# A change to a kernel

A Trainium2 kernel in Tile. Each change is traced through the code before it is run; then its result is given, and at the end why.

## The inputs

From the reference program:

~~~python
D_MODEL = 1024
BATCH = 1
SEQ = 256
DEPTH = 2
CTX_LEN = 256
GRID_W = 64
EPS = 1e-6
ROPE_BASE = 10000.0
BLOCK = 128
A_HEADS = 4
A_QK = 32
A_V = 2 * A_QK
A_W = A_HEADS * A_V
B_HEADS = 6
B_KV = 2
B_HD = 64
WINDOW = 128
B_W = B_HEADS * B_HD
C_HEADS = 4
C_DK = 48
C_DV = 96
C_GATE_RANK = 16
C_GATE_NORM = 16.0
C_CHUNK = 64
C_W = C_HEADS * C_DV
MIX_W = A_W + B_W + C_W
A_QK_W = A_HEADS * 2 * A_QK
B_KV_W = B_KV * B_HD
C_QK_W = C_HEADS * C_DK
IN_SIZES = (A_QK_W, A_QK_W, A_W, B_W, B_KV_W, B_KV_W, C_QK_W, C_QK_W, C_W, C_W, 2 * C_GATE_RANK)
IN_W = 2 * A_QK_W + A_W + B_W + 2 * B_KV_W + 2 * C_QK_W + 2 * C_W + 2 * C_GATE_RANK
D_FF = 2816
N_EXPERTS = 8
TOP_K = 2
D_FF_EXPERT = 3584
kernel_name = 'hybrid_diffattn_swa_gla_moe_prefix_trunk'
_drawn_inputs = setup_inputs
def setup_inputs(seed: int = 0) -> dict:
    key = jax.random.key(seed)
    ks = jax.random.split(key, 26)
    f32 = jnp.float32
    n_dense = (DEPTH + 1) // 2
    n_moe = DEPTH // 2
    def nrm(k, shape, fan_in, gain=1.0):
        return jax.random.normal(k, shape, f32) * (gain * fan_in ** -0.5)
    def gain(k, shape):
        return 1.0 + 0.05 * jax.random.normal(k, shape, f32)
    return {
        'x': jax.random.normal(ks[0], (BATCH, SEQ, D_MODEL), f32),
        'c': jax.random.normal(ks[1], (BATCH, D_MODEL), f32),
        'ctx': jax.random.normal(ks[2], (BATCH, CTX_LEN, D_MODEL), f32),
        'c_ctx': jax.random.normal(ks[3], (D_MODEL,), f32),
        'norm1_g': gain(ks[4], (DEPTH, D_MODEL)),
        'norm2_g': gain(ks[5], (DEPTH, D_MODEL)),
        'ada_w': nrm(ks[6], (DEPTH, D_MODEL, 6 * D_MODEL), D_MODEL, 0.5),
        'ada_b': 0.02 * jax.random.normal(ks[7], (DEPTH, 6 * D_MODEL), f32),
        'w_in': nrm(ks[8], (DEPTH, D_MODEL, IN_W), D_MODEL),
        'w_out': nrm(ks[9], (DEPTH, MIX_W, D_MODEL), MIX_W),
        'a_lambda': 0.1 * jax.random.normal(ks[10], (DEPTH, 4, A_QK), f32),
        'a_norm_g': gain(ks[11], (DEPTH, A_V)),
        'b_sink': jax.random.normal(ks[12], (DEPTH, B_HEADS), f32),
        'c_gate_w2': nrm(ks[13], (DEPTH, 2, C_GATE_RANK, C_HEADS * C_DK), C_GATE_RANK),
        'c_gate_b': 1.0 + 0.1 * jax.random.normal(ks[14], (DEPTH, 2, C_HEADS * C_DK), f32),
        'c_norm_g': gain(ks[15], (DEPTH, C_DV)),
        'ffn_w_gate': nrm(ks[16], (n_dense, D_MODEL, D_FF), D_MODEL),
        'ffn_w_up': nrm(ks[17], (n_dense, D_MODEL, D_FF), D_MODEL),
        'ffn_w_down': nrm(ks[18], (n_dense, D_FF, D_MODEL), D_FF),
        'moe_router': nrm(ks[19], (n_moe, D_MODEL, N_EXPERTS), D_MODEL),
        'moe_w_gate': nrm(ks[20], (n_moe, N_EXPERTS, D_MODEL, D_FF_EXPERT), D_MODEL),
        'moe_w_up': nrm(ks[21], (n_moe, N_EXPERTS, D_MODEL, D_FF_EXPERT), D_MODEL),
        'moe_w_down': nrm(ks[22], (n_moe, N_EXPERTS, D_FF_EXPERT, D_MODEL), D_FF_EXPERT),
        'final_g': gain(ks[23], (D_MODEL,)),
    }
def setup_inputs(seed=0):
    import zlib
    import numpy as np
    out = dict(_drawn_inputs(seed))
    spreads = {}
    factors = {'a_lambda': 4.475, 'a_norm_g': 4.74, 'b_sink': 8.0, 'c_gate_b': 5.132, 'c_norm_g': 5.649}
    for name, (base, spread) in spreads.items():
        noise = np.random.default_rng([zlib.crc32(name.encode()), seed]).standard_normal(out[name].shape)
        drawn = base * np.exp(spread * noise) if base else spread * noise
        out[name] = jnp.asarray(drawn.astype(out[name].dtype))
    for name, factor in factors.items():
        out[name] = (out[name] * factor).astype(out[name].dtype)
    return out
~~~

## The kernel

This version passes the check below. Parts that the changes do not touch are left out, as marked.

~~~python
import itertools
import math
from contextlib import ExitStack
import numpy as np
import concourse.bass as bass
import concourse.tile as tile
from concourse import mybir
from concourse._compat import with_exitstack
F32 = mybir.dt.float32
F32R = mybir.dt.float32r
BF = mybir.dt.bfloat16
I32 = mybir.dt.int32
U32 = mybir.dt.uint32
AF = mybir.ActivationFunctionType
OP = mybir.AluOpType
# ... lines 16 to 18 left out
KD = 8
TOK = 512
DFF = 2816
NE = 8
FE = 3584
# ... lines 24 to 76 left out
class Plan:
# ... lines 78 to 82 left out
    def add(self, engine, us, f, after=(), rank=0.0, take=(), give=(), order=()):
        after = [a for a in after if a is not None] + [self.last[n] for n in order if n in self.last]
# ... lines 85 to 93 left out
    def run(self):
        ends, clock, order = {}, {}, []
# ... lines 96 to 102 left out
        while ready:
            best = None
            for i, t in ready.items():
                engine, us, f, after, rank, take, give = self.ops[i]
# ... lines 107 to 119 left out
            engine, us, f, after, rank, take, give = self.ops[i]
# ... lines 121 to 143 left out
def trunk(ctx: ExitStack, tc: tile.TileContext, A, out, dbg=None):
# ... lines 145 to 150 left out
    ring = ctx.enter_context(tc.tile_pool(name="ring", bufs=1))
# ... lines 152 to 154 left out
    k2 = phase.enter_context(tc.tile_pool(name="k2", bufs=1))
    def P2(nm="big"):
        return ps.tile([128, 2, 512], F32, name=nm, tag="big", bufs=2)
    def P1(shape=(128, 512), nm="sm"):
        return ps.tile(list(shape), F32, name=nm, tag="sm", bufs=4)
    def KT(shape=(128, 512), dt=F32, nm="t"):
        return longs.tile(list(shape), dt, name=nm, tag="long", bufs=24)
    def K2(shape=(128, 512), dt=F32, nm="t"):
        return k2.tile(list(shape), dt, name=nm, tag="work", bufs=10)
# ... lines 164 to 176 left out
    tt = nc.vector.tensor_tensor
    ts = nc.vector.tensor_scalar
    stt = nc.vector.scalar_tensor_tensor
    mm = nc.tensor.matmul
# ... lines 181 to 192 left out
    ident = C("ident")
# ... lines 194 to 199 left out
        return ring.tile([128, 2048], F32, name="raw", tag="raw", bufs=2)[:, :nk * cols].rearrange("p (k f) -> p k f", k=nk)
    def rsqrt_steps(get, scale, nm):
        w = []
        def begin():
            dst, src = get()
# ... lines 205 to 217 left out
    def rsqrt(dst, src, scale, nm, between=None):
# ... lines 219 to 234 left out
    def start():
# ... lines 236 to 249 left out
        def turned(i, h):
            w[i, h] = P1(nm="xtp")
            for k in range(4):
                nc.tensor.transpose(w[i, h][:, k * 128:(k + 1) * 128], w["x"][:, i, (h * 4 + k) * 128:(h * 4 + k + 1) * 128], ident)
# ... lines 254 to 295 left out
    def rsqrt_ops(get, scale, nm, after, rank, give=()):
# ... lines 297 to 300 left out
    def parts(make, n, after, rank, take=(), give=(), order=()):
# ... lines 302 to 311 left out
    class Weights:
        def __init__(self, load, us, nk, n, rank, views, pieces=None, rings=("hi", "lo"), after=(), load_rank=None):
# ... lines 314 to 317 left out
            for k in range(nk):
# ... lines 319 to 324 left out
                first = h if k == 0 else first
# ... lines 326 to 331 left out
    def ada(l, b0, nb, rings, rank, after=()):
        w = {"raw": []}
        n = nb * 128
        per = KD // len(rings)
# ... lines 336 to 345 left out
        def products(i):
# ... lines 347 to 354 left out
        def turned():
            w["pt"] = P1((128, nb, 4, 32), nm="adat")
            for m in range(nb):
                nc.tensor.transpose(w["pt"][:, m].rearrange("p g c -> p (g c)"), w["rows"][:, m * 128:(m + 1) * 128], ident)
        def sums():
            o = mods[l][:, b0:b0 + nb, :]
            nc.vector.tensor_reduce(o, w["pt"][:, :, :, 0:2].rearrange("p m g s -> p m s g"), axis=AX.X, op=OP.add)
# ... lines 362 to 377 left out
    def split(dst_hi, dst_lo, src, pieces=1):
# ... lines 379 to 384 left out
    def squares(k, t0, t1, after, rank, place=None):
        n = t1 - t0
        if k == 0:
            def first():
# ... lines 389 to 452 left out
    def norm_mod(l, sec_sc, g, sec_sh, after, rank, lead=None):
        a = consts.tile([128, KD, 2], F32, name=f"a{sec_sc}_{l}")
        t, tiles, shared = {}, {}, {}
# ... lines 456 to 461 left out
        def places():
            for x in ("hi", "lo"):
                t[x] = k16.tile([128, KD, 512], F32R, name="h" + x, tag="b16", bufs=2)
        one = len(after) == 1
        last = None
        for half, before in enumerate(after):
# ... lines 468 to 476 left out
            if half == 0:
                first = add("none", 0.0, places, [b], rank, ["b16", "b16"])
# ... lines 479 to 490 left out
        hi = ring.tile([128, 2048], F32R, name="whi", tag="hi", bufs=2)[:, :n].rearrange("p (k f) -> p k f", k=shape[1])
# ... lines 492 to 496 left out
        raw = wraw(4, cols)
# ... lines 498 to 504 left out
        mm(o, lh, rh, start=start, stop=False)
        mm(o, lh, rl, start=False, stop=False)
        mm(o, ll, rh, start=False, stop=stop)
    def gated(l, kk, p, halves):
        for half in halves:
            s = slice(half * 256, half * 256 + 256)
            stt(xT[:, kk, s], p[:, s], mods[l][:, 16 + kk, 1 - half:2 - half], xT[:, kk, s], op0=OP.mult, op1=OP.add)
# ... lines 512 to 555 left out
    def new_hl():
        wh = ring.tile([128, 2048], F32R, name="whi", tag="hi", bufs=2)
        wl = ring.tile([128, 2048], F32R, name="wlo", tag="lo", bufs=2)
        return wh, wl
    def accumulators(kinds):
# ... lines 561 to 569 left out
        take, give, mate, first = [], [], [], False
        for j, x in enumerate(kinds):
            first = x == "big" and not first
# ... lines 573 to 576 left out
    def group(weights, n_out, one, us, rank, take, korder=False, needs=lambda j, kk: ()):
        last, base = {}, 0
        for w in weights:
            todo = [(j, k) for j in range(n_out) for k in range(len(w.ready))]
# ... lines 581 to 595 left out
    def group_halves(weights, starts, one, ranks, take, tiles):
        last = {}
        rows = [(w, k) for w in weights for k in range(len(w.ready))]
        for half in range(2):
            for kk, (w, k) in enumerate(rows):
                todo = [j for j, t0 in enumerate(starts) if t0 < half * 256 + 256]
# ... lines 602 to 614 left out
    def weights_C(l, hk, rank, load_rank=None):
        def pieces(w, k):
            wh, wl = [v[:, k].rearrange("p (a b) -> p a b", a=8) for v in w.w]
# ... lines 618 to 642 left out
    def mixing(l, base, t, tiles, wC, started=None):
# ... lines 644 to 646 left out
        src = A["w_in"][l]
# ... lines 648 to 658 left out
        def dmajor(ws, outs, rank, korder=False):
# ... lines 660 to 664 left out
            ends = group(ws, len(outs), one, lambda j: 0.0013 * (TOK - outs[j][3]), rank, take, korder,
# ... lines 666 to 668 left out
        def tmajor(ws, nm, ts_, fin, rank):
# ... lines 670 to 675 left out
            ends = group(ws, len(ts_), one, lambda j: 0.49, rank, take, False, lambda j, kk: of_tile(kk))
# ... lines 677 to 713 left out
        def prepC(i, rank, after=()):
# ... lines 715 to 794 left out
        def step(dr, i, rank, first=False, update=True):
# ... lines 796 to 830 left out
        def outC(i, have, rank):
# ... lines 832 to 870 left out
            def turned():
                w["tp"] = P1((128, 3, 128), nm="tpC")
                tf = w["t"].rearrange("p h f -> p (h f)")
                for j in range(3):
                    nc.tensor.transpose(w["tp"][:, j, :], tf[:, j * 128:(j + 1) * 128], ident)
# ... lines 876 to 887 left out
        def groupC(rank):
            def places():
                for j in range(2):
                    mix["C", j] = k2.tile([128, 3, 512], F32R, name="mixC", tag="mixC", bufs=2)
                G["S"] = k2.tile([128, 2, 2, 96], F32, name="stC", tag="stC", bufs=1)
# ... lines 893 to 935 left out
        def high_low(o, src_, q0_, n, after, rank, give=()):
            return parts(lambda: [(*[v[:, q0_:] for v in o()], src_()[:, q0_:])], n, after, rank, ["long", "work"], give)[1]
        def new_keys(nm):
            def places():
                keys[nm] = KT(dt=F32R, nm="thi"), K2(dt=F32R, nm="tlo")
                return keys[nm]
# ... lines 942 to 969 left out
        def scores(o, b, g, qs, k, nk, more=False):
# ... lines 971 to 992 left out
        def unit(qt, i, S, S_us, after, rank, highest_, scale, final):
            nk = 256 if qt < 2 else 512
# ... lines 995 to 1007 left out
        def unitA(tq, qt, hh, first, i, rank):
# ... lines 1009 to 1018 left out
            def difference():
                e, nk = u["e"], u["nk"]
# ... lines 1021 to 1081 left out
        def finA(tq, rank):
# ... lines 1083 to 1099 left out
            def spread():
                w["pr"] = P1(nm="rbA")
                for i, qt in enumerate(qts):
                    for j in range(2):
                        mm(w["pr"][64 * j:64 * j + 64, qt * 128:(qt + 1) * 128], w["r"][:, i, j:j + 1].to_broadcast([128, 64]),
                           ident, start=True, stop=True)
# ... lines 1106 to 1108 left out
            def places():
                mix["A", tq] = KT(dt=F32R, nm="thi"), K2(dt=F32R, nm="tlo")
                return mix["A", tq]
# ... lines 1112 to 1119 left out
        def out_C(m, rank, have):
            def load():
                outs[m // 2] = k2.tile([128, 3, 256], F32, name="oCw", tag="sp", bufs=2)
# ... lines 1123 to 1127 left out
            def products(k):
# ... lines 1129 to 1141 left out
        outs = {}
        R = base
# ... lines 1144 to 1178 left out
        R = base + 600
# ... lines 1180 to 1184 left out
        units = []
# ... lines 1186 to 1204 left out
    def out_proj(l, base, mix, done, end, squares_place=None):
        last = l == 1
        q0 = 256 if last else 0
        src = A["w_out"][l]
# ... lines 1209 to 1227 left out
        R = base + 5200
# ... lines 1229 to 1233 left out
        for c in range(2):
            R = base + 5200 + 100 * c
            halves = [slice(q0, TOK)] if last or c == 0 else [slice(0, 256), slice(256, TOK)]
            for h, s in enumerate(halves):
                packed = len(halves) == 2
                at, take, give, mate = accumulators(["sm"] * 2 if packed else ["sm"] * 4 if last and c == 1 else ["big"] * 4)
                ends = {}
                order = [(m, g) for m in range(4) for g in range(2)]
                if packed and h == 1:
                    order = [(m, g) for x in range(2) for g in range(2) for m in (x, x + 2)]
                pe = None
                for m, g in order:
                    def product(m=m, g=g, c=c, s=s, at=at, packed=packed):
                        p = at(m // 2)[:, m % 2 * 256:m % 2 * 256 + 256] if packed else at(m)[:, s]
                        w = wB[c] if g else wA
                        ms = m * 128 if g else c * 512 + m * 128
                        for k, x in enumerate(groups[g]):
                            ph, pl_ = mix[x]
                            mm3(p, w.w[0][:, k, ms:ms + 128], w.w[1][:, k, ms:ms + 128], ph[:, s], pl_[:, s], g + k == 0, g * k == 2)
# ... lines 1253 to 1282 left out
    def ffn(base, t, tiles, first_rank):
# ... lines 1284 to 1292 left out
        for g in range(2):
            f0 = g * 1408
            H = []
            ready = []
            for ci, (c0, cn) in enumerate(((0, 512), (512, 512), (1024, 384))):
                R = base + 1000 * g + 100 * ci
                n = cn // 128
                gu = []
                for i, w_ in enumerate((wg, wu)):
                    if (g, ci, i) == (0, 0, 0):
# ... lines 1303 to 1315 left out
                        ends = group_halves(ws, [0] * 4, one, (R, R + 1), take, tiles)
                    else:
                        ws = weights(w_, [(f0 + c0, cn)], R + 10 * i)
                        at, take, give, mate = accumulators((["sm"] * 4 if (g, ci, i) == (0, 0, 1) else ["big", "big", "sm", "sm"])[:n])
                        ends, prev = {}, None
                        for hk in range(2):
                            for m in range(n):
# ... lines 1323 to 1327 left out
                                prev = ends[m] = add("PE", 2.6, lambda w=ws[hk], m=m, hk=hk, at=at: chunk_product(w, m, hk, at),
                                                     after, R + 10 * i, take[m] if new else (), ws[hk].rings if end else (),
                                                     ["big"] if new and "big" in take[m] else ())
                    read += list(ends.values())
                    gu.append((at, give, ends))
                (at_g, give_g, ends_g), (at_u, give_u, ends_u) = gu
                prev = [None, None]
                for m in range(n):
                    w = {}
                    def gate(m=m, w=w, at=at_g):
                        w["sg"] = K2(nm="fsg")
                        act(w["sg"], at(m), AF.Silu)
                    def make(w=w):
                        w["h"] = KT(dt=F32R, nm="fhh"), KT(dt=F32R, nm="fhl")
                        return [(*w["h"], w["sg"])]
                    a = silu = prev[0] = add("ACT", 0.52, gate, [ends_g[m], prev[0]], R + 12, ["work"], give_g[m])
                    a = prev[1] = add("DVE", 0.62, lambda m=m, w=w, at=at_u: tt(w["sg"], w["sg"], at(m), op=OP.mult),
                                      [a, ends_u[m], prev[1]], R + 12, (), give_u[m])
                    ready.append(parts(make, 512, [a], R + 12, ["long", "long"], ["work"])[1])
                    H.append(w)
                for x in range(2):
                    if fill:
                        ada(*fill.pop(0), ["mixC", "mixC"], R + 12 + x, read[-1:])
# ... lines 1351 to 1354 left out
            for c in range(2):
                R = base + 1000 * g + 400 + 100 * c
# ... lines 1357 to 1360 left out
                for h, s in enumerate([slice(0, 256), slice(256, TOK)] if final else [slice(0, TOK)]):
                    at, take, give, mate = accumulators(["sm"] * 2 if final else ["big", "big", "sm", "sm"])
                    prev, ends, pe = {}, {}, None
                    order = [(i, m) for m in range(4) for i in range(3)] if final else [(i, m) for i in range(3) for m in range(4)]
                    if final and h == 1:
                        order = [(i, m) for x in range(2) for i in range(3) for m in (x, x + 2)]
                    for i, m in order:
                        def product(i=i, m=m, w=ws[i], at=at, s=s, final=final, H=H, k0=k0s[i]):
                            p = at(m // 2)[:, m % 2 * 256:m % 2 * 256 + 256] if final else at(m)
                            ms = slice(m * 128, m * 128 + 128)
                            for k in range(len(w.ready)):
                                hh, hl = H[k0 + k]["h"]
                                mm3(p, w.w[0][:, k, ms], w.w[1][:, k, ms], hh[:, s], hl[:, s], i + k == 0,
                                    i == 2 and k == len(w.ready) - 1)
                        kn = len(ws[i].ready)
                        after = [*ws[i].ready, *ready[k0s[i]:k0s[i] + kn], ends.get(m)]
                        new = m not in ends
                        tk = (take[m // 2] if m % 2 == 0 else ()) if final else take[m]
                        finish = m == 3 and (h == 1 or not final)
                        after.append(pe)
                        pe = ends[m] = prev[i, m] = add("PE", 0.0013 * (s.stop - s.start) * kn, product, after, R + h * 50,
                                                   tk if new else (), ws[i].rings if finish else (),
                                                   ["big"] if new and "big" in tk else ())
                    used += list(ends.values())
                    before = None
                    for m in range(4):
                        kk = c * 4 + m
                        def onto(m=m, kk=kk, at=at, final=final, h=h):
                            for x in ((h,) if final else range(2)):
                                v = slice(x * 256, x * 256 + 256)
# ... lines 1391 to 1393 left out
                        e = ends[m // 2 * 2 + 1 if final else mate[m]]
                        before = add("DVE", 0.0016 * (s.stop - s.start), onto, [ends[m], e, before, mod[0, 40 + kk]], R + 3, (), gv)
                        if g == 1:
                            q = squares(kk, s.start, s.stop, [before, silu], R + 4)
                            for x in range(2):
                                if s.start < x * 256 + 256 and s.stop > x * 256:
                                    sums[x].append(q)
                if fill:
                    ada(*fill.pop(0), ["mixC", "mixC"], R + 12, read[-1:])
# ... lines 1403 to 1406 left out
    before = [have_x[0]]
    wC = []
    for k in range(0, KD, 2):
        before = ada(0, k, 2, ["long"] * 4, k - 10, before)
        before = ada(0, 8 + k, 2, ["long"] * 4, k - 9, before)
        if k % 4 == 0:
            wC.append(weights_C(0, k // 4, 0.005 + k / 100, k - 9))
    t, tiles = norm_mod(0, 1, g1g[0], 0, [have_x], 0)
    mix, done, end = mixing(0, 0, t, tiles, wC)
    sums = out_proj(0, 0, mix, done, end)
    t, tiles = norm_mod(0, 4, g2g[0], 3, sums, 52, 49)
    sums = ffn(6000, t, tiles, 52.005)
    t, tiles = norm_mod(1, 1, g1g[1], 0, sums, 7505, 7502)
    wC = [weights_C(1, hk, 7505.005 + 0.04 * hk, 8100) for hk in range(2)]
    outs = [("qC", 0, 0, 0), ("kC", 0, 256, 0), ("kC", 1, 384, 0), ("qC", 1, 128, 256)]
    at, take, give, mate = accumulators(["big"] * 4)
    def first_products(j, kk, w, k, s):
        o = outs[j][2]
        mm3(at(j)[:, s], w.w[0][:, k, o:o + 128], w.w[1][:, k, o:o + 128], t["hi"][:, kk, s], t["lo"][:, kk, s],
            kk == 0, kk == KD - 1)
    ends = group_halves(wC, [o[3] for o in outs], first_products, (8110, 8111), take, tiles)
# ... lines 1428 to 1434 stand in the diff
        return n < len(todo) and todo[n][1] == 0 and todo[n][0] % 2 == 0
    def expert(e):
        return [A[n][0, bass.ds(e, 1)].rearrange("o d f -> (o d) f") for n in wnames]
    def parts_in(w, c, j):
        return [w[j][hk * 512:(hk + 1) * 512, c * 512:c * 512 + 512] for hk in range(2)]
# ... lines 1440 to 1473 stand in the diff
        return ring.tile([128, 2048], F32, name="mraw", tag="raw", bufs=2).rearrange("p (k f) -> p k f", k=4)
    places = []
    splits = [0]
    parts = {}
    def new_parts():
        n = splits[0] % 3
        splits[0] += 1
        t = [mo.tile([128, 2048], F32R, name="mhi", tag="hi", bufs=1) if n == 2 else
# ... lines 1482 to 1488 left out
    def prepare(i, hi=(0, 2), lo=(0, 2), n=2):
        if i >= len(slots):
            return
        if i not in parts:
            parts[i] = new_parts()
        raw, c = home[i], 4 // n
        for j in range(n):
            for k in range(c * j, c * j + c, 1 if isinstance(raw, list) else c):
                v = slice(k, k + (1 if isinstance(raw, list) else c))
                h, l = [t[:, v] for t in parts[i]]
                w = raw[k][:, None] if isinstance(raw, list) else raw[:, v]
                if j in range(*hi):
                    copy_act(h, w)
                if j in range(*lo):
# ... lines 1503 to 1509 stand in the diff
        places.extend([t[:, 0], t[:, 1]])
    def early(i):
        if i in (5, 6):
            load([KT(nm="early") for _ in range(4)], i)
            return
        if i > 3:
            places.append(ring_raw())
        load(places[i] if i < 4 else places[-1], i)
    R = 15400
# ... lines 1519 to 1525 left out
    for j in range(4):
        x = add("ACT", 0.52, lambda j=j: prepare(0, (j, j + 1), (0, 0), 4), [x, *done["w_out"].ready], R + j, ["hi", "lo"] if j == 0 else ())
        if j < 2:
            add("DVE", 0.6, lambda j=j: prepare(0, (4, 4), (j, j + 1), 4), [x], R + j)
    x = early_loads[1]
    for j in range(2):
        x = add("ACT", 0.52, lambda j=j: prepare(1, (j, j + 1), (0, 0), 4), [x, *done["w_out"].ready], R + 4 + j, ["hi", "lo"] if j == 0 else ())
    fgain = consts.tile([128, KD], F32)
    final = {}
    def final_load():
        final["r"] = K2((KD, 128), nm="prow")
        nc.sync.dma_start(out=final["r"], in_=A["final_g"].rearrange("(k p) -> k p", p=128))
    def final_turned():
        final["p"] = P1(nm="ppt")
        nc.tensor.transpose(final["p"][:, :KD], final["r"], ident[:KD, :KD])
    x = add("DMA", 0.45, final_load, [have_x[0]], 10300, ["work"])
    x = add("PE", 0.1, final_turned, [x], 10300, ["sm"], ["work"])
    add("DVE", 0.1, lambda: ts(fgain, final["p"][:, :KD], -0.5, None, op0=OP.mult), [x], 10300, (), ["sm"])
    by_hand = ctx.enter_context(ExitStack())
    by_hand.enter_context(tc.manual_schedule())
    plan.run()
    dump("xa1", xT)
    a2, a2_part = amul(1, 4, g2g[1], "a2_1")
    a2_part()
    phase.close()
    mo = ctx.enter_context(tc.tile_pool(name="moe", bufs=1))
    load(mo.tile([128, 4, 512], F32, name="more0"))
    sumsq["t"] = sumsq_last
    h2 = [KT(nm="h2").rearrange("p (k t c) -> p k t c", k=2, t=2) for _ in range(4)]
# ... lines 1555 to 1561 stand in the diff
    def eight(p, src):
        for k in range(KD):
            nc.tensor.transpose(p[:, k // 4, k % 4 * 128:k % 4 * 128 + 128], src(k), ident)
    def two(t):
        return t.rearrange("p (a b) -> p a b", a=2)
    fixed = {}
    def part_tile(nm, dt=F32):
        if nm in fixed:
            fixed[nm].append(fixed[nm].pop(0))
# ... lines 1571 to 1573 left out
    def tokens(t):
        px.append(P2("xtk"))
        eight(px[t], lambda k: xT[:, k, 256 + t * 128:384 + t * 128])
    def hidden_rows(t):
        ph.append(P2("h2t"))
        eight(ph[t], lambda k: h2[k // 2][:, k % 2, t])
        copy_act(two(thi[:, t, :]), ph[t])
    def hidden_low(t):
        tt(two(tlo[:, t, :]), ph[t], two(thi[:, t, :]), op=OP.subtract)
# ... lines 1583 to 1587 left out
    prepare(1, (2, 4), (0, 0), 4)
    prepare(0, (4, 4), (2, 3), 4)
    for t in range(2):
        tokens(t)
    def gap():
        residual(0)
        prepare(0, (4, 4), (3, 4), 4)
    rsqrt(*norm.for_root(), 1.0 / D, "nr", gap)
    norm.spread()
    prepare(1, (4, 4), (0, 1), 4)
    plT = P1((NE, 256), nm="lgp")
    for k in range(KD):
        norm.gained(k)
        norm.shifted(k, h2[k // 2][:, k % 2])
        mm(plT, rt[:, k, :], h2[k // 2][:, k % 2].rearrange("p t c -> p (t c)"), start=k == 0, stop=k == KD - 1)
    prepare(1, (4, 4), (1, 3), 4)
    lgT = KT(nm="lgT")[:NE, :256]
    nc.vector.tensor_copy(lgT, plT)
    pl = P1((128, 2, NE), nm="lgt")
    for t in range(2):
        nc.tensor.transpose(pl[:, t, :], lgT[:, t * 128:(t + 1) * 128], ident[:NE, :NE])
    residual(1)
    prepare(2, (0, 2), (0, 0), 4)
# ... lines 1611 to 1615 left out
    lg = mo.tile([128, 2, NE], F32, name="lg")
    nc.vector.tensor_copy(lg, pl)
    rank = mo.tile([128, 2, NE], F32, name="rank")
    cmp_, tie = [KT(nm=nm)[:, :128].rearrange("p (t a b) -> p t a b", t=2, a=NE) for nm in ("cmp", "tie")]
    elow = C("elow").bitcast(U32).rearrange("p (a b) -> p a b", a=NE)[:, None].to_broadcast([128, 2, NE, NE])
    own = lg[:, :, :, None].to_broadcast([128, 2, NE, NE])
    oth = lg[:, :, None, :].to_broadcast([128, 2, NE, NE])
    tt(cmp_, oth, own, op=OP.is_gt)
    tt(tie, oth, own, op=OP.is_ge)
    nc.vector.copy_predicated(cmp_, elow, tie)
    nc.vector.tensor_reduce(rank, cmp_, axis=AX.X, op=OP.add)
    selb = mo.tile([128, 2, NE], F32, name="selb")
    ts(selb, rank, 2.0, None, op0=OP.is_lt)
    ppos = P1((128, 2, NE), nm="ppos")
    mm(ppos[:, 0, :], C("before"), selb[:, 0, :], start=True, stop=True)
    mm(ppos[:, 1, :], C("before"), selb[:, 1, :], start=True, stop=False)
    mm(ppos[:, 1, :], onesq, selb[:, 0, :], start=False, stop=True)
    prepare(1, (4, 4), (3, 4), 4)
    pos = mo.tile([128, 2, NE], F32, name="pos")
    stt(pos, ppos, 1.0, selb, op0=OP.add, op1=OP.mult)
    OH = {}
    def one_hot(e0):
        OH[e0 // 2] = mo.tile([128, 2, 2, 128], F32R, name="OH", tag="OH", bufs=2)
        tt(OH[e0 // 2], C("iota")[:, None, None].to_broadcast([128, 2, 2, 128]),
           pos[:, :, e0:e0 + 2, None].to_broadcast([128, 2, 2, 128]), op=OP.is_equal)
    def gathering(oh, n):
        xh, xl = [[part_tile(nm, F32R)[:, :2 * n].rearrange("p (k s) -> p k s", k=2) for _ in range(4)] for nm in ("xh", "xl")]
        def piece(k, dst, src, copy):
            p = P1((128, 2, 256), nm="gth")[:, :, :n]
            for kk in range(2):
                for t in range(2):
                    mm(p[:, kk, :], src[:, t, (k + kk) * 128:(k + kk + 1) * 128], oh[t], start=t == 0, stop=t == 1)
            copy(dst[k // 2], p)
        return (xh, xl), [lambda k=k, v=v: piece(k, *v) for k in range(0, KD, 2)
# ... lines 1650 to 1653 left out
    prepare(2, (2, 4), (0, 0), 4)
    for t in range(2):
        hidden_low(t)
    sel = mo.tile([128, 2, 2, NE], F32, name="sel")
    tv = mo.tile([128, 2, 2], F32, name="tv")
    tmp = mo.tile([128, 2, 2, NE], F32, name="tmp")
    ex = mo.tile([128, 2, 2], F32, name="ex")
    comb = mo.tile([128, 2, NE], F32, name="comb")
# ... lines 1662 to 1664 left out
    def their_logits():
        for n in range(2):
            tt(tmp[:, n], sel[:, n], lg, op=OP.mult)
    def as_values():
        for n in range(2):
            nc.vector.tensor_reduce(tv[:, n, :], tmp[:, n], axis=AX.X, op=OP.add)
    def exponential():
        tt(ex[:, 1], tv[:, 1], tv[:, 0], op=OP.subtract)
# ... lines 1673 to 1680 left out
    combine = [lambda: ts(ex[:, 0], ex[:, 1], 1.0, None, op0=OP.add), lambda: nc.vector.reciprocal(ex[:, 0], ex[:, 0]),
               lambda: tt(ex[:, 1], ex[:, 1], ex[:, 0], op=OP.mult), lambda: combined(1), lambda: combined(0)]
    X = {}
    X[0], gather = pair(0)
    for f in gather[::2]:
        f()
    for f, g in zip(gather[1::2], (chosen, their_logits, as_values, exponential)):
        f()
        g()
    most = mo.tile([1, 1], mybir.dt.int32, name="most")
    def largest_count():
        pcnt = P1((1, NE), nm="pcnt")
        for t in range(2):
            mm(pcnt, ones, selb[:, t, :], start=t == 0, stop=t == 1)
        cmax = mo.tile([1, 1], F32, name="cmax")
        nc.vector.tensor_reduce(cmax, pcnt, axis=AX.X, op=OP.max)
        nc.vector.tensor_copy(most, cmax)
    rows = {}
    def row(p, v, h):
        for k in range(4):
            mm(p[:, k * 128:(k + 1) * 128], v[:, h * 4 + k].to_broadcast([128, 128]), ident, start=True, stop=True)
    def g2_row(h):
        if h == 0:
            rows["g2row"] = [KT(nm="g2row") for _ in range(2)]
        p = P1(nm="rowp")
        row(p, mods[1][:, 40:48, 0:1], h)
# ... lines 1707 to 1737 stand in the diff
            u["o"] = mo.tile([128, 256], F32R, name="ohT", tag="ohT", bufs=1)
            p = P1((128, 256), nm="ohp")
            for t in range(2):
                nc.tensor.transpose(p[:, t * 128:(t + 1) * 128], oh[t].bitcast(F32), ident)
            copy_act(u["o"], p)
        def gated(h):
            u["y", h] = part_tile("my")
            tt(u["y", h], py[h], rows["g2row"][h], op=OP.mult)
        def parts_(h):
            u["p", h] = [part_tile("gated", F32R) for _ in range(2)]
            split(*u["p", h], u["y", h])
        def back(h, t):
            p = P1(nm="sct")
            for i in range(2):
                mm(p, u["o"][:, t * 128:(t + 1) * 128], u["p", h][i], start=i == 0, stop=i == 1)
            stt(acc[t][h], p, weight[t], acc[t][h], op0=OP.mult, op1=OP.add)
        def last():
            u["y", 1] = part_tile("my")
            pieces = [slice(256 * c, 256 * c + 256) for c in range(2)]
            for c in pieces:
                tt(u["y", 1][:, c], py[1][:, c], rows["g2row"][1][:, c], op=OP.mult)
            p = [[P1(nm="sct") for t in range(2)] for h in range(2)]
            for t in range(2):
                for i in range(2):
                    mm(p[0][t], u["o"][:, t * 128:(t + 1) * 128], u["p", 0][i], start=i == 0, stop=i == 1)
                for c in pieces:
                    mm(p[1][t][:, c], u["o"][:, t * 128:(t + 1) * 128].bitcast(F32), u["y", 1][:, c], start=True, stop=True)
            return [[lambda h=h, t=t: stt(acc[t][h], p[h][t], weight[t], acc[t][h], op0=OP.mult, op1=OP.add)
                     for t in range(2)] for h in range(2)]
        return {"turned": turned, "last": last, **{(f.__name__, h): lambda f=f, h=h: f(h) for h in range(2) for f in (gated, parts_)},
                **{("back", h, t): lambda h=h, t=t: back(h, t) for h in range(2) for t in range(2)}}
    def final_norm(last=None):
        ss = mo.tile([128, 2, 2], F32, name="fss", tag="fss")
        var, rs, tmp = [mo.tile([128, 2], F32, name=nm, tag=nm) for nm in ("fvar", "frs", "ftmp")]
        y = [[part_tile("fy") for h in range(2)] for t in range(2)]
        v = acc
        before = last and last()
        p = P2("rowf")
# ... lines 1776 to 1801 left out
        begin(1)
        newton(0)
        scaled(0, 0)
        root(1)
        scaled(0, 1)
        newton(1)
        for h in range(2):
            scaled(1, h)
    later = {16 + i: [f] for i, f in enumerate(combine)}
    later[25] = [largest_count]
    for h in range(2):
        later[12 + 2 * h] = [lambda h=h: g2_row(h)]
    per = 6 * NCH
    for e in range(2, NE, 2):
        later.setdefault(per * e - 20, []).append(lambda e=e: one_hot(e))
# ... lines 1817 to 1862 stand in the diff
        if kind == "down" and h == 0 and final:
            scatter["gated", 0]()
            prepare(i + 1, (n_, n_), (n_ - 1, n_), n_)
            scatter["parts_", 0]()
        if kind == "down" and h == 1 and c == NCH - 1:
            if final:
                final_norm(scatter["last"])
            else:
                scatter["gated", 0]()
                for j, f in ((1, ("gated", 1)), (3, ("parts_", 0)), (5, ("back", 0, 0)), (6, ("back", 0, 1)),
                             (8, ("parts_", 1)), (10, ("back", 1, 0)), (11, ("back", 1, 1))):
# ... lines 1874 to 1876 left out
    with tc.If(largest > 128):
        for nm, n, dt in (("xh", 4, F32R), ("xl", 4, F32R), ("hid", 2, F32R), ("gated", 2, F32R), ("oh", 1, F32R),
# ... lines 1879 to 1883 left out
        with tc.For_i(0, NE, 1) as e:
            col = mo.tile([128, 2, 2], F32, name="col")
            for i, v in enumerate((pos, comb)):
# ... lines 1887 to 1890 left out
                ts(oh[:, t, :], C("iota"), col[:, 0, t:t + 1], None, op0=OP.is_equal)
            oh = [oh[:, t, :] for t in range(2)]
            w = expert(e)
            x, pieces = gathering(oh, 128)
            for f in pieces:
                f()
            py = [P1(nm=f"py{h}") for h in range(2)]
            def at_once(src):
                p = places[0]
# ... lines 1900 to 1915 stand in the diff
                for v in (("gated", h), ("parts_", h), ("back", h, 0), ("back", h, 1)):
                    f[v]()
        final_norm()
_INS = ["x", "c", "ctx", "c_ctx", "norm1_g", "norm2_g", "ada_w", "ada_b", "w_in", "w_out", "a_lambda", "a_norm_g",
        "b_sink", "c_gate_w2", "c_gate_b", "c_norm_g", "ffn_w_gate", "ffn_w_up", "ffn_w_down", "moe_router",
        "moe_w_gate", "moe_w_up", "moe_w_down", "final_g"]
# ... lines 1922 to 1928 stand in the diff
         for n, a in arrays.items()}
    out = nc.dram_tensor("out", (1, 256, D), F32, kind="ExternalOutput").ap()
    with tile.TileContext(nc) as tc:
        trunk(tc, A, out)
    r = run_bass_kernel_spmd(nc, [arrays], core_ids=[0])
    return r.results[0]["out"]
~~~

## The check

Each version is built for the chip and then run in the instruction-level simulator with its race detector on. The run must end, and the outputs must be finite and agree with the reference within bounds. A version can fail by a data race, a semaphore race, a deadlock, NaN or inf, wrong values, a read of memory that it has not written, or a refusal by the build. The simulator fills memory that was never written with NaN and refuses most reads of bytes that still belong to an earlier tile. Tile gives a tile its slot at its first write; tiles of one tag take their slots in the order in which the code first writes them, while other ready work may be reordered; a deadlock over slots is found when the kernel is built.

## Change 1, to the kernel above

~~~diff
--- before.py
+++ after.py
@@ -1428,7 +1428,8 @@
     mix, done, end = mixing(1, 10000, t, tiles, None, (outs, at, ends, give, mate))
     sumsq_last = consts.tile([128, 256], F32)
     out_proj(1, 10000, mix, done, end, sumsq_last)
-    NCH = FE // 512
+    CHUNKS = [(0, 1024), (1024, 1024), (2048, 1024), (3072, 512)]
+    NCH = len(CHUNKS)
     todo = [(e, c) for e in range(NE) for c in range(NCH)]
     wnames = ("moe_w_gate", "moe_w_up", "moe_w_down")
     def new_pair(n):
@@ -1440,34 +1441,49 @@
     def parts_out(w, c):
         return [w[2][c * 512:c * 512 + 512, h * 512:(h + 1) * 512] for h in range(2)]
     W = [expert(e) for e in range(NE)]
-    slots = [("gate", 0, h) for h in range(2)]
+    def pieces_of(kind, n):
+        return [(kind, n, h) for h in range(CHUNKS[todo[n][1]][1] // 256)] if n < len(todo) else []
+    slots = pieces_of("gate", 0)
     for n in range(len(todo)):
-        slots += [("up", n, h) for h in range(2)]
-        gate = [("gate", n + 1, h) for h in range(2) if n + 1 < len(todo)]
-        down_ = [("down", n, h) for h in range(2)]
+        slots += pieces_of("up", n)
+        gate, down_ = pieces_of("gate", n + 1), pieces_of("down", n)
         if n == len(todo) - 2:
             slots += gate
         elif n == len(todo) - 1:
-            slots += [("down", n - 1, h) for h in range(2)] + down_
+            slots += pieces_of("down", n - 1) + down_
         else:
             slots += down_ + gate if new_pair(n + 1) else gate + down_
+    def paired(n):
+        return n < len(todo) - 1
+    def wide(kind, n):
+        return paired(n) if kind == "down" else CHUNKS[todo[n][1]][1] == 1024
+    def units(kind, n, h):
+        if wide(kind, n):
+            return [(2 * h + j // 2, j % 2) for j in range(4)]
+        return [(j, h) if kind == "down" else (4 * h + j, 0) for j in range(4)]
     def source(kind, n, h):
         e, c = todo[n]
-        return (parts_out(W[e], c) if kind == "down" else parts_in(W[e], c, ("gate", "up").index(kind)))[h]
-    ONCE = 5
+        f, nf = CHUNKS[c]
+        if kind == "down":
+            w = W[e][2][f:f + nf]
+            return (w[h * 256:h * 256 + 256].rearrange("(p k) f -> p k f", p=128) if paired(n) else
+                    w[:, h * 512:h * 512 + 512].rearrange("(k p) f -> p k f", p=128))
+        r = 256 if nf == 1024 else 512
+        return W[e][("gate", "up").index(kind)][h * r:h * r + r, f:f + nf].rearrange("(k p) f -> p k f", p=128)
+    ONCE = (5, 6)
     count = [0]
     home = {}
     def load(raw, i=None):
         i = count[0] if i is None else i
         if i < len(slots):
-            src = source(*slots[i]).rearrange("(k p) f -> p k f", p=128)
-            if isinstance(raw, list):
-                for k, v in enumerate(raw):
-                    nc.sync.dma_start(out=v, in_=src[:, k])
+            src = source(*slots[i])
+            if isinstance(raw, list) or i + 8 >= len(slots):
+                for j in range(4):
+                    v = src[:, j // 2, j % 2 * 512:j % 2 * 512 + 512] if wide(*slots[i][:2]) else src[:, j]
+                    nc.sync.dma_start(out=raw[j] if isinstance(raw, list) else raw[:, j], in_=v)
             else:
-                for k in range(0, 4, 1 if i + 8 >= len(slots) else 4):
-                    v = slice(k, k + (1 if i + 8 >= len(slots) else 4))
-                    nc.sync.dma_start(out=raw[:, v], in_=src[:, v])
+                nk = src.shape[1]
+                nc.sync.dma_start(out=raw.rearrange("p (k x) f -> p k (x f)", k=nk), in_=src)
             home[i] = raw
         count[0] += 1
     def ring_raw():
@@ -1503,7 +1519,7 @@
                     tt(l, w, h, op=OP.subtract)
         if lo[1] == n:
             home.pop(i)
-            if i != ONCE:
+            if i not in ONCE:
                 load(raw)
     def early_places():
         t = k16.tile([128, 2, 4, 512], F32, name="early", tag="b16", bufs=2)
@@ -1555,7 +1571,7 @@
     thi = mo.tile([128, 2, D], F32R, name="thi")
     tlo = mo.tile([128, 2, D], F32R, name="tlo")
     acc = [[KT(nm="acc") for h in range(2)] for t in range(2)]
-    for i in range(2):
+    for i in range(3):
         load(mo.tile([128, 4, 512], F32, name=f"more{i + 1}"))
     onesq = mo.tile([128, 128], F32, name="onesq")
     nc.gpsimd.memset(onesq, 1.0)
@@ -1707,31 +1723,38 @@
         copy_act(rows["g2row"][h], p)
     def order(by_rows):
         return [[(i, k) for i in range(3)] for k in range(4)] if by_rows else [[(i, k) for k in range(4)] for i in range(3)]
-    def gate_up(w, x, o, hk, out, passes):
+    def gate_up(w, x, o, us, outs, passes):
         (xh, xl), (wh, wl) = x, w
-        for i, k in passes:
+        for i, j in passes:
             a, b = ((xh, wh), (xh, wl), (xl, wh))[i]
-            kk = hk * 4 + k
-            mm(out, a[kk // 2][:, kk % 2, o:o + 128], b[:, k, :], start=i + kk == 0, stop=i == 2 and kk == KD - 1)
-    def hidden(gu):
+            kk, q = us[j]
+            mm(outs[q], a[kk // 2][:, kk % 2, o:o + 128], b[:, j, :], start=i + kk == 0, stop=i == 2 and kk == KD - 1)
+    def hidden(gs, in_pairs):
         u = {"t": []}
-        def product():
-            u["s"] = sg = mo.tile([128, 512], F32, name="msg", tag="msg", bufs=1)
-            act(sg, gu[:, 0, :], AF.Silu)
-            tt(sg, sg, gu[:, 1, :], op=OP.mult)
-        def parts_():
+        def places(v):
+            return v.rearrange("p (h x k) -> p h k x", h=2, k=2) if in_pairs else v.rearrange("p (h k x) -> p h k x", h=2, k=2)
+        def gated():
+            u["s"] = mo.tile([128, 2, 512], F32, name="msg", tag="msg", bufs=1)
+            for q, g in enumerate(gs):
+                act(u["s"][:, q].rearrange("p (h k x) -> p h k x", h=2, k=2), places(g), AF.Silu)
+        def product(us):
+            for q, v in enumerate(us):
+                s = u["s"][:, q].rearrange("p (h k x) -> p h k x", h=2, k=2)
+                tt(s, s, places(v), op=OP.mult)
+        def parts_(q):
             pt = P1(nm="mtp")
             for k in range(4):
-                nc.tensor.transpose(pt[:, k * 128:(k + 1) * 128], u["s"][:, k * 128:(k + 1) * 128], ident)
+                nc.tensor.transpose(pt[:, k * 128:(k + 1) * 128], u["s"][:, q, k * 128:(k + 1) * 128], ident)
             hid_t = [part_tile("hid", F32R) for _ in range(2)]
-            u["t"] += [v.rearrange("p (k s) -> p k s", k=4) for v in hid_t]
+            u["t"].append([v.rearrange("p (k s) -> p k s", k=4) for v in hid_t])
             split(*hid_t, pt)
-        return u["t"], product, parts_
-    def down(w, c, out, th, tl, passes):
+        return u["t"], gated, product, [lambda q=q: parts_(q) for q in range(len(gs))]
+    def down(w, us, outs, t, passes, first, nk):
         wh, wl = w
-        for i, k in passes:
-            a, b = ((th, wh), (th, wl), (tl, wh))[i]
-            mm(out, a[:, k, :], b[:, k, :], start=i + c + k == 0, stop=i == 2 and c == NCH - 1 and k == 3)
+        for i, j in passes:
+            kk, q = us[j]
+            a, b = ((0, wh), (0, wl), (1, wh))[i]
+            mm(outs[q], t[kk // 4][a][:, kk % 4, :], b[:, j, :], start=first and i + kk == 0, stop=i == 2 and kk + 1 == nk)
     def scattering(oh, weight, py):
         u = {}
         def turned():
@@ -1817,46 +1840,49 @@
     def at(i, f):
         later.setdefault(i, []).append(f)
     gus, py, hid, within = {}, {}, {}, {}
-    near = len(slots) - 5
+    silus, products = {}, {}
     for i, (kind, n, h) in enumerate(slots):
         e, c = todo[n]
-        if kind == "gate" and h == 0:
-            gus[n] = P2("gu")
+        nq = CHUNKS[c][1] // 512
+        ends = h == 2 * nq - 1
+        if kind != "down" and h == 0:
+            p = P2(kind)
+            gus[kind] = [p[:, q, :] for q in range(nq)]
         if kind == "down" and h == 0 and c == 0:
             py[e] = [P1(nm=f"py{j}") for j in range(2)]
         final = n == len(todo) - 1
         n_ = 4 if i + 10 >= len(slots) else 2
         w = parts[i]
+        us = units(kind, n, h)
         for j, passes in enumerate(order(i + 10 >= len(slots))):
             if kind == "down":
-                down(w, c, py[e][h], *hid[n], passes)
+                down(w, us, py[e], hid[n], passes, c == 0, 2 * CHUNKS[c][1] // 256 if c == NCH - 1 else -1)
             else:
-                gate_up(w, X[e // 2], 128 * (e % 2), h, gus[n][:, ("gate", "up").index(kind), :], passes)
+                gate_up(w, X[e // 2], 128 * (e % 2), us, gus[kind], passes)
             if (i, j) in within:
                 within.pop((i, j))()
-            if i not in (near, near + 1):
-                if j == 0 and i > 0:
-                    prepare(i + 2, (0, n_), (0, 0), n_)
-                if j == 1:
-                    prepare(i + 2, (n_, n_), (0, n_ - (i == len(slots) - 3)), n_)
+            if j == 0 and i > 0:
+                prepare(i + 2, (0, n_), (0, 0), n_)
+            if j == 1:
+                prepare(i + 2, (n_, n_), (0, n_ - (i == len(slots) - 3)), n_)
         for f in later.pop(i, ()):
             f()
-        if kind == "up" and h == 1:
-            hid[n], product, turned = hidden(gus.pop(n))
-            product()
-            if i == near:
-                prepare(i + 2, (0, n_), (0, n_), n_)
+        if kind == "gate" and ends:
+            hid[n], silus[n], products[n], turned = hidden(gus["gate"], paired(n))
+        if kind == "up" and h == 0:
+            silus.pop(n)()
+        if kind == "up" and ends:
+            products.pop(n)(gus["up"])
             if not new_pair(n + 1):
-                within[{len(todo) - 2: (i + 3, 0), len(todo) - 1: (i + 1, 3)}.get(n, (i + 2, 0))] = turned
+                for q in range(nq):
+                    within[i + 2 + q, 0] = turned[q]
             else:
                 X[(e + 1) // 2], gather = pair(e + 1)
-                for f in gather[:4] + [turned] + gather[4:6]:
+                for f in gather[:4] + turned + gather[4:6]:
                     f()
                 later[i + 1] = gather[6:] + later.get(i + 1, [])
         if i == len(slots) - 3:
             nc.scalar.preload_act_table_set("natural_log_exp_and_others")
-        if i == near + 1:
-            prepare(i + 2, (0, n_), (0, n_), n_)
         if kind == "up" and h == 0 and c == NCH - 2:
             scatter = scattering([OH[e // 2][:, t, e % 2, :] for t in range(2)], [comb[:, t, e:e + 1] for t in range(2)], py[e])
             scatter["turned"]()
@@ -1900,16 +1926,18 @@
                 places.append(places.pop(0))
                 nc.sync.dma_start(out=p, in_=src.rearrange("(k p) f -> p k f", p=128))
                 return halves(p)
-            for c in range(NCH):
+            for c in range(FE // 512):
                 gu = P2("gu")
                 for j in range(2):
                     for h, src in enumerate(parts_in(w, c, j)):
-                        gate_up(at_once(src), x, 0, h, gu[:, j, :], sum(order(False), []))
-                t, product, turned = hidden(gu)
-                product()
-                turned()
+                        gate_up(at_once(src), x, 0, [(4 * h + k, 0) for k in range(4)], [gu[:, j, :]], sum(order(False), []))
+                t, gated, product, turned = hidden([gu[:, 0, :]], False)
+                gated()
+                product([gu[:, 1, :]])
+                turned[0]()
                 for h, src in enumerate(parts_out(w, c)):
-                    down(at_once(src), c, py[h], *t, sum(order(False), []))
+                    down(at_once(src), [(k, h) for k in range(4)], py, t, sum(order(False), []), c == 0,
+                         4 if c == FE // 512 - 1 else -1)
             f = scattering(oh, [col[:, 1, t:t + 1] for t in range(2)], py)
             f["turned"]()
             for h in range(2):
@@ -1922,7 +1950,7 @@
 def kernel(**inputs):
     import concourse.bacc as bacc
     from concourse.bass_utils import run_bass_kernel_spmd
-    nc = bacc.Bacc("TRN2", target_bir_lowering=False, num_devices=1)
+    nc = bacc.Bacc("TRN2", target_bir_lowering=False, num_devices=1, dynamic_dma_scratch_size=4096)
     arrays = {f"in_{n}": np.ascontiguousarray(inputs[n]) for n in _INS}
     arrays["in_consts"] = CARR
     A = {n[3:]: nc.dram_tensor(n, a.shape, mybir.dt.from_np(a.dtype), kind="ExternalInput").ap()
~~~

### Trace

1. Hunks in order.
- `CHUNKS`: NCH goes from 7 to 4, `todo` from 56 to 32 entries.
- `pieces_of`, `wide`, `units`, `source`, `load`: new slot list and DMA patterns; `ONCE = (5, 6)`.
- `prepare`: slots 5 and 6 do not refill.
- A third `more` tile in pool `moe`.
- `gate_up`, `hidden`, `down`: unit indices; `msg` becomes [128, 2, 512]; `hid` tiles per q.
- Main loop: one `P2` each for gate and up (tag big); silu, product and `turned` placed anew; `near` removed.
- Fallback loop under `tc.If`.
- `dynamic_dma_scratch_size=4096`.

2. Slot numbers. Each expert has 3·(4+4+4+2) = 42 slots, equal to the printed `per = 6 * NCH` at the old 7. With NCH = 4, `per` becomes 24. Expert 0: gate0 0-3, up0 4-7, gate1 8-11, down0 12-15, up1 16-19, gate2 20-23, down1 24-27, up2 28-31, gate3 32-33, down2 34-37, up3 38-39, gate4 40-43, down3 44-45, up4 46-49. Expert 1 ends with up7 80-81, down7 82-83, gate8 84-87, since `new_pair(8)` holds. The total is 336.

3. What does `per = 24` move? `one_hot(e)` stands at `per * e - 20`: 28, 76, 124 instead of 64, 148, 232. Tag `OH` has two slots. Are they free?
- `one_hot(2)` at 28 takes the second slot.
- `one_hot(4)` at 76 needs the slot of `OH[0]`. Its last reader is `scatter["turned"]` of expert 1 at `kind == "up" and h == 0 and c == NCH - 2`, up6 h0, slot 70. That precedes 76, so the slot is released.
- `one_hot(6)` at 124 needs a third slot while `OH[1]` and `OH[2]` exist. Expert 2 runs up8 88-91, gate9 92-95, down8 96-99, up9 100-103, gate10 104-107, down9 108-111, up10 112-115. Its `turned` reads `OH[1]` at 112. Expert 3 lies 42 slots later: up14 h0 is slot 154, where the transposes read `oh[t]`, taken from `OH[e // 2]` = `OH[1]`. `OH[2]` is first read by `pair(4)` at up15 h1, slot 165.

So the write of `OH[3]` by `tt` on VectorE at slot 124 waits for a release that comes at slot 154 at the earliest.

4. Does that wait close a cycle? The code calls `by_hand.enter_context(tc.manual_schedule())` before `plan.run()`, and no printed line closes `by_hand` before the main loop; left-out lines could. The Trainium skill, "PSUM — Partial Sum Buffer", states that the VectorE queue is strict FIFO and that matmuls start and complete in program order. With emission order kept, the `tt` at 124 stands ahead of the `tt(l, w, h, op=OP.subtract)` that `prepare` issues at slot 125 for slot 127. The matmuls of slot 127 read that low part and precede the transposes of slot 154 on TensorE. `OH[3]` waits on slot 154, which waits on slot 127, which waits behind `OH[3]`. In the passing version `one_hot(6)` at 232 comes long after expert 3's last read of `OH[1]`. The cycle is over slots and appears at build.

5. Weight layouts. Wide gate piece h: rows `h*256..`, shape [128, 2, 1024], stored as `p (k x) f`, so j = 2k + x; `units` gives kk = 2h + j//2, q = j%2, which matches. `start` falls on h=0, i=0, j=0,1, each in its own bank `p[:, q, :]`. Narrow chunk: r = 512, kk = 4h + j, q = 0. Paired down: `(p k)` puts row 2p + k on partition p. `places` views a column as h·256 + 2x + k and stores it at block 2h + k, position x. Block kk = 2h + j//2 is read as `t[kk // 4]`, `kk % 4`, consistent for q = 0 and 1. For n = 31 the down is unpaired, with units (j, h) and an identity view. `nk` = 4 for c = 3 stops at kk = 3. Both `places` views have three free dims and read PSUM as the single PSUM input.

6. Are `hid[n]` entries present before `down` reads them? n=0: `turned[q]` at (9, 0) and (10, 0), down0 at 12. n=2: up2 ends at 31, turned at (33, 0) and (34, 0). Down2 h0 (34) reads kk 0,1 from `t[0]`; `t[1]` is first read at 36. n=30: down30 follows up31, well after. n=31: up31 328-329, down30 330-333, down31 334-335; turned at (331, 0), inside the row order's j range. n=7: called directly before down7. No index runs ahead.

7. Tag big, two slots. Gate0 A (slot 0), up0 B (4), silu reads A after slot 4, product reads B after 7, gate1 at 8 reuses A, up1 at 16 reuses B. `msg` has one slot: silu1 after slot 16 follows the transposes at 9 and 10. For n=3, silu after 38 follows (34, 0). In the final stretch silu31 after 328 needs turned30, placed at 327 and 328 j=0 (up30 ends 325, gate31 326-327), both earlier. These releases all precede their takers.

8. `hid` slots. A wide chunk holds four `hid` tiles. At the end, turned31 at 331 asks for two more while down30 reads `t[0]` through 331 and `t[1]` through 333. The split at (331, 0) may wait for later matmuls of slot 331. The bufs of `part_tile` are left out, so no finding is drawn here.

9. Load ring. `load` without i uses `count[0]`. Slot 6 is a list of `long` tiles and now stays unrefilled, while `more3` replaces it, so the number of circulating buffers is unchanged. `raw.rearrange("p (k x) f -> p k (x f)")` needs a contiguous [4, 512] view; `ring_raw`, the `more` tiles and `t[:, 0]` supply it. The early load calls are partly left out.

10. Space. `more3` adds 8 KiB and `msg` 2 KiB per partition; the scratch falls from 16 KiB to 4 KiB if the argument counts bytes, a net gain of 2 KiB. The total cannot be formed from the printed lines. The printed DMAs are all on `nc.sync`.

11. Fallback. `hidden([gu[:, 0, :]], False)` writes and reads only q = 0 of `msg`; the units (k, h) and `nk` = 4 at c = 6 reproduce the old flags.

12. Weighing. The layouts, flags and PSUM use close. The unchanged `per = 6 * NCH` pulls `one_hot(6)` to slot 124, thirty slots before `OH[1]` is last read, and under the manual order this blocks VectorE against TensorE. This fault is met at build, before any value is computed. It would vanish only if the schedule were free to hold back that one `tt`. A space refusal or a `hid` stall ranks lower, being unproven. The forecast is a deadlock.

Verdict before the run: it deadlocks (chance of passing: 10 in 100).

### Result

The version deadlocked.

~~~text
DeadlockException: Deadlock detected!
Tile OH_11940 (needed by I-11941, InstTensorTensor from kernel.py::1655) is waiting for a slot of tag 'OH' (without tag= or offset=, a tile's tag is its name) of pool 'moe' (bufs=2); all of that tag's slots are held by OH_10841, OH_9774.
Tile mhi_12012 (needed by I-12014, InstActivation from kernel.py::182) is waiting for a slot of tag 'hi' of pool 'ring' (bufs=2); all of that tag's slots are held by mhi_11955, mhi_11993.
If the tiles on a line above must be live at the same time, raise bufs= for their tag or give some of them another tag.
  line 1959, in kernel: with tile.TileContext(nc) as tc:
~~~

## Trying a fix

Steps 3 and 4 found it. `OH_11940`, wanted by I-11941 at `kernel.py::1655`, is `OH[3]`; `OH_10841` and `OH_9774` fill `bufs=2`. `mhi_12012` is queued behind. The stale line is `per = 6 * NCH`; the repair tried here supplies the true 42 slots per expert.

~~~diff
--- before.py
+++ after.py
@@ -1835,5 +1835,5 @@
     for h in range(2):
         later[12 + 2 * h] = [lambda h=h: g2_row(h)]
-    per = 6 * NCH
+    per = len(slots) // NE
     for e in range(2, NE, 2):
         later.setdefault(per * e - 20, []).append(lambda e=e: one_hot(e))
~~~

With 336 slots and NE = 8, `per` is 42, so `one_hot` stands at 64, 148 and 232. `OH[0]` is last read at 70 and `OH[1]` at 154, and pairs are gathered at 81, 165 and 249, so two slots suffice. The `hid` tiles already served nine wide chunks' turns before the stall. The risk left is a fault in the final slots that the first deadlock hid; it seems less likely than a pass. Chance of passing: 77 in 100.

The patched version passed the check.

The patched version passed the check and was not run on a chip. The run confirms that restoring 42 ends the stall and that no space refusal or later deadlock was hidden behind it; it tests no hunk alone. The patch cures the fault for the check, adds no order and gives up no part of the change. The gathering slots and the `hid` remark rest in part on left-out lines (`pair`, `part_tile`).

## Why change 1 failed

The deciding rule comes from the check's text and the message: tiles of one tag are first written in code order, and a third `OH` tile waits until one of the two held is released. Before the change, `6 * NCH` equalled the slots of an expert, so `one_hot(6)` stood at 232, after expert 3's read of `OH[1]` at slot 158 of that order.

On a chip. The build stops while the instructions are being ordered, so no program exists and nothing reaches a chip.

The trace in hindsight. Step 1 miscounts one item: `more3` is the fourth `more` tile in pool `moe`, after `more0`, `more1` and `more2`, not the third. Steps 2 to 4 decided the case. Step 4 rested on `by_hand` staying open through left-out lines; the deadlock on tag `OH` agrees with that. Step 3's read of `OH[2]` by `pair(4)` rested on `pair`, which is not printed in full. Steps 8, 9 and 10 left the `hid` slots, the early loads and the space total open. The patched version differs in `per` alone, so it keeps those lines, and they did not fail the check.

To carry over. When a change redefines a count such as `NCH`, recompute every untouched constant derived from it. Then compare each moved first write of a tile with the last read of the tile whose slot it needs under that tag's `bufs`.
